# A change to a kernel

A Trainium2 kernel in Tile. Each change is traced through the code before it is run; then its result is given, and at the end why.

## The inputs

From the reference program:

~~~python
D_MODEL = 1024
BATCH = 1
SEQ = 512
DEPTH = 1
N_RET_HEADS = 8
RET_HEAD_DIM = D_MODEL // N_RET_HEADS
RET_WIDTH = N_RET_HEADS * RET_HEAD_DIM
RET_CHUNK = 128
ROPE_BASE = 10000.0
CONV_WIDTH = D_MODEL
CONV_GROUPS = 8
CONV_K = 3
FFN_HIDDEN = -(-8 * D_MODEL // (3 * 256)) * 256
EPS = 1e-6
N_MOD = 6
IN_SPLITS = [RET_WIDTH, RET_WIDTH, RET_WIDTH, RET_WIDTH,
             CONV_WIDTH, CONV_WIDTH, CONV_WIDTH,
             D_MODEL, D_MODEL]
IN_COLS = sum(IN_SPLITS)
N_DIFF_HEADS = 4
DIFF_HEAD_DIM = 64
DIFF_V_DIM = 2 * DIFF_HEAD_DIM
DIFF_WIDTH = N_DIFF_HEADS * DIFF_V_DIM
N_MLSTM_HEADS = 4
MLSTM_QK_DIM = 64
MLSTM_V_DIM = 128
MLSTM_WIDTH = N_MLSTM_HEADS * MLSTM_V_DIM
MIX_WIDTH = DIFF_WIDTH + MLSTM_WIDTH
CONV_WIDTH_2 = 4
CHUNK = 64
Q_BLOCK = 128
D_FF = 4 * D_MODEL
ROPE_THETA = 10000.0
IN_WIDTH = sum(IN_SIZES)
IN_OFFSETS = tuple(int(o) for o in np.cumsum(IN_SIZES)[:-1])
CONV_CH = 2 * N_MLSTM_HEADS * MLSTM_QK_DIM
_drawn_inputs = setup_inputs
def setup_inputs(seed=0):
    out = dict(first_inputs(seed))
    for name, value in second_inputs(seed + 1).items():
        if name != "x":
            out[name + "_2"] = value
    return out
def setup_inputs(seed=0):
    import zlib
    import numpy as np
    out = dict(_drawn_inputs(seed))
    spreads = {}
    factors = {'norm_mix_g': 8.0,
     'norm_ffn_g': 64.0,
     'conv_b_2': 8.0,
     'b_igate_2': 64.0,
     'lambda_k2_2': 6.128,
     'ret_w_out': 3.312}
    for name, (base, spread) in spreads.items():
        noise = np.random.default_rng([zlib.crc32(name.encode()), seed]).standard_normal(out[name].shape)
        drawn = base * np.exp(spread * noise) if base else spread * noise
        out[name] = __import__('jax').numpy.asarray(drawn.astype(out[name].dtype))
    for name, factor in factors.items():
        out[name] = (out[name] * factor).astype(out[name].dtype)
    return out
~~~

## The kernel

This version passes the check below. Parts that the changes do not touch are left out, as marked.

~~~python
import math
from contextlib import ExitStack
import concourse.bass as bass
import concourse.tile as tile
from concourse import mybir
from concourse._compat import with_exitstack
F32 = mybir.dt.float32
F32R = mybir.dt.float32r
I32 = mybir.dt.int32
AF = mybir.ActivationFunctionType
ALU = mybir.AluOpType
AX = mybir.AxisListType
P = 128
S = 512
D = 1024
KT = 8
NCH = 4
EPS = 1e-6
FF1 = 2816
KF1 = FF1 // P
FF2 = 4096
KF2 = FF2 // P
F_SPLIT = 16
W0 = 7
U_SPLIT = 10
DL = dict(
    rp=9.0, ro=6.0, rz=7.0, n1=2.2, n2=1.6, f1=2.5, f2=3.0, f3=2.0, g1=5.0, g2=1.5, g3=15.0, mb=5.0, mp=7.0, mz=9.0,
    d1=4.0, d2=2.0, d3=5.0, d4=5.0, d5=6.0, h1=4.0, h2=2.0, lanes=2, pool=0,
)
BUFS = dict(a=50, b=16, r=4)
TAGS = {n: "b" for n in (
    "dm rp0 rp1 rp2 rq0 rq1 rq2 roc rz ry md0 md1 md2 mp0 mp1 mp2 msq mnz mnt de dsq dp0 dp1 dp2 doc dnz scA scB "
    "s2q s3q s4q saq sbq r3s").split()}
TAGS.update({n: "r" for n in "qa qs ka ks dqa dqs dka dks cc u t0 modt mu mt fs ut xsq".split()})
PBUFS = dict(ps=4, pb=4)
PTAGS = {n: "pb" for n in (
    "cs xt rs0 rs1 rs2 rot ro rzt s2s s3s s4s sas sbs rfb rab r2b r3b r4b gb gg ge gm mb ms0 ms1 ms2 mo0 mo1 mzt "
    "ds dt dot do dzt").split()}
LAM_INIT = 0.8 - 0.6 * math.exp(-0.3 * 0)
AW = 520
V_NMG, V_NFG, V_FNG, V_PRE, V_POST, V_MLP = 0, 8, 16, 24, 32, 40
V_CW = 48
V_ADB = 72
V_CW2 = 120
V_CB2 = 136
V_DN = 140
V_MN = 141
V_N = 145
R_LAM, R_BI, R_BF = 0, 256, 260
R_N = 264
M_SHM, M_SCM, M_GTM, M_SHF, M_SCF, M_GTF = 0, 8, 16, 24, 32, 40
ADA_ORDER = [s for k in range(KT) for s in (M_SHM + k, M_SCM + k)] + [M_GTM + k for k in range(KT)]
ADA_ORDER += [s for k in range(KT) for s in (M_SHF + k, M_SCF + k)] + [M_GTF + k for k in range(KT)]
def _units():
    u = [("w0", k, W0 * P) for k in range(KT)]
    n = 0
    def main(count):
        nonlocal n
        u.extend(("ws", n + i, 1024) for i in range(count))
        n += count
    main(18 + 4 * 8 - 1 + 8 * 4 + 8)
    main(2 * KF1 + KF1)
    main(4)
    u.extend(("wm", i, 1040) for i in range(4))
    main(8 + 4 + 4 + 8 + 32 + 32)
    return u, n
@with_exitstack
def two_blocks_kernel(ctx: ExitStack, tc: tile.TileContext, args: dict, out: bass.AP, taps=None):
    nc = tc.nc
    taps = taps or {}
    const = ctx.enter_context(tc.tile_pool(name="const", bufs=1))
    pr = ctx.enter_context(tc.tile_pool(name="raw", bufs=6))
    pw = ctx.enter_context(tc.tile_pool(name="w", bufs=4))
    pa = ctx.enter_context(tc.tile_pool(name="a", bufs=1))
    pt = ctx.enter_context(tc.tile_pool(name="t", bufs=2))
    pp = ctx.enter_context(tc.tile_pool(name="ps", bufs=4, space=bass.MemoryType.PSUM))
    def A(name, dt=F32, w=S, tag=None):
        tag = tag or TAGS.get(name, "a")
        return pa.tile([P, AW], dt, tag=tag, name=name, bufs=BUFS[tag])[:, 0:w]
    def AR(name, w=S, tag=None):
        tag = tag or TAGS.get(name, "a")
        return A(name + "h", F32R, w, tag), A(name + "l", F32R, w, tag)
    def PS(name, tag=None):
        tag = tag or PTAGS.get(name, "ps")
        return pp.tile([P, S], F32, tag=tag, name=name, bufs=PBUFS[tag])
    def tap(name, ap):
        if name in taps:
            nc.sync.dma_start(out=taps[name], in_=ap)
    clock = [0.0]
    tasks = []
    def cost(n, passes=1):
        clock[0] += passes * max(n / 2.4 + 2.5, 107.0) / 1000.0
    def spawn(gen, delay=0.0):
        tasks.append([clock[0] + delay, gen])
        return tasks[-1]
    def advance(t):
        try:
            t[0] = clock[0] + next(t[1])
        except StopIteration:
            tasks.remove(t)
    def tick():
        for t in tasks:
            if t[0] <= clock[0]:
                advance(t)
                return
    waiting = []
    def queue(gen):
        def run():
            yield from gen
            lanes[0] -= 1
            start()
        waiting.append(run())
        start()
    lanes = [0]
    def start():
        while waiting and lanes[0] < DL["lanes"]:
            lanes[0] += 1
            spawn(waiting.pop(0))
    def finish(*which):
        while True:
            left = [t for t in tasks if not which or t in which]
            if not left:
                return
            t = min(left, key=lambda t: t[0])
            clock[0] = max(clock[0], t[0])
            advance(t)
    def mm3(o, a, b, first, last):
        cost(b[0].free_size(), 3)
        nc.tensor.matmul(o, a[0], b[0], start=first, stop=False)
        nc.tensor.matmul(o, a[0], b[1], start=False, stop=False)
        nc.tensor.matmul(o, a[1], b[0], start=False, stop=last)
    def split_hi(dst, src, scale=None, bias=None):
        kw = {}
        if scale is not None:
            kw["scale"] = scale
        if bias is not None:
            kw["bias"] = bias
        nc.scalar.activation(out=dst[0], in_=src, func=AF.Identity if kw else AF.Copy, **kw)
    def split_lo(dst, src, scale=None, bias=None, eng=None):
        if scale is None and bias is None:
            (eng or nc.vector).tensor_tensor(out=dst[1], in0=src, in1=dst[0], op=ALU.subtract)
        else:
            assert scale is None or bias is None
            nc.vector.scalar_tensor_tensor(
                out=dst[1], in0=src, scalar=bias if scale is None else scale, in1=dst[0],
                op0=ALU.add if scale is None else ALU.mult, op1=ALU.subtract,
            )
    def split(dst, src, scale=None, bias=None):
        split_hi(dst, src, scale, bias)
        split_lo(dst, src, scale, bias)
    units, _ = _units()
    raws, parts = {}, {}
    state = {"raw": 0, "hi": 0, "lo": 0, "next": 0, "ahead": 0, "pool": 0}
    SPLIT_AHEAD = 3
    def emit_raw(upto):
        while state["raw"] < min(upto, len(units)):
            i = state["raw"]
            name, idx, w = units[i]
            raws[i] = pr.tile([P, 1040], F32, tag="raw", name="raw")[:, 0:w]
            nc.sync.dma_start(out=raws[i], in_=args[name][idx])
            state["raw"] += 1
    def emit_hi(upto):
        while state["hi"] < min(upto, len(units)):
            i = state["hi"]
            emit_raw(i + 1)
            w = units[i][2]
            hi = pw.tile([P, 1040], F32R, tag="wh", name="wh")[:, 0:w]
            lo = pw.tile([P, 1040], F32R, tag="wl", name="wl")[:, 0:w]
            parts[i] = (hi, lo)
            split_hi(parts[i], raws[i])
            state["hi"] += 1
    def emit_lo(upto):
        while state["lo"] < min(upto, len(units)):
            i = state["lo"]
            emit_hi(i + 1)
            pool = state["pool"] and i % state["pool"] == 0
            split_lo(parts[i], raws.pop(i), eng=nc.gpsimd if pool else nc.vector)
            state["lo"] += 1
    def wnext(a, b, held=0):
        n = state["next"]
        state["next"] += 1
        ahead = state["ahead"]
        emit_hi(n + 1 + max(ahead - held, 0))
        emit_lo(n + max(ahead - max(held, 1) + 1, 1))
        hi, lo = parts.pop(n)
        return hi.rearrange("p (a b) -> p a b", a=a), lo.rearrange("p (a b) -> p a b", a=a)
    def proj_fm(o, act):
        h, l = wnext(KT, P)
        for k in range(KT):
            mm3(o, (h[:, k, :], l[:, k, :]), act[k], k == 0, k == KT - 1)
            tick()
    crow = pr.tile([P, 1040], F32, tag="raw", name="crow")[0:1, 0:D]
    nc.sync.dma_start(out=crow, in_=args["c"])
    vec = const.tile([P, V_N], F32, name="vec")
    nc.sync.dma_start(out=vec, in_=args["vec"])
    ident = const.tile([P, P], F32, name="ident")
    nc.sync.dma_start(out=ident, in_=args["ident"])
    ones = const.tile([P, P], F32, name="ones")
    nc.gpsimd.memset(ones, 1.0)
    mhalf = const.tile([P, 16], F32, name="mhalf")
    nc.gpsimd.memset(mhalf, -0.5)
    halfpi = const.tile([P, 1], F32, name="halfpi")
    nc.gpsimd.memset(halfpi, math.pi / 2)
    mod = const.tile([P, 48], F32, name="mod")
    gm = const.tile([P, 48], F32, name="gm")
    def small(name, w, dt=F32):
        return pt.tile([P, 8], dt, tag=name, name=name)[:, 0:w]
    def rstd(name, ssum, w, n=D):
        v = small(name + "v", w)
        nc.vector.tensor_scalar(out=v, in0=ssum, scalar1=1.0 / n, scalar2=EPS, op0=ALU.mult, op1=ALU.add)
        r = small(name + "r", w)
        nc.gpsimd.tensor_tensor(out=r, in0=v, in1=mhalf[:, 0:w], op=ALU.pow)
        return r
    ALL = slice(0, S)
    HALF = (slice(0, 256), slice(256, 512))
    class SumSq:
        def __init__(self, name, eng):
            self.name, self.eng, self.acc, self.last = name, eng, None, None
        def add(self, m, src, sl=ALL, scale=None):
            kw = {} if scale is None else {"scale": scale}
            q = {0: self.acc, KT - 1: self.last}.get(m)
            if q is None:
                q = A(self.name + "q")
                if m == 0:
                    self.acc = q
                elif m == KT - 1:
                    self.last = q
            nc.scalar.activation(out=q[:, sl], in_=src, func=AF.Square, **kw)
            if 0 < m < KT - 1:
                self.eng.tensor_tensor(out=self.acc[:, sl], in0=self.acc[:, sl], in1=q[:, sl], op=ALU.add)
        def done(self, chunks=range(NCH)):
            ps = PS(self.name + "s")
            for i, j in enumerate(chunks):
                c = slice(j * P, (j + 1) * P)
                nc.tensor.matmul(ps[:, i : i + 1], self.acc[:, c], ones[:, 0:1], start=True, stop=False)
                nc.tensor.matmul(ps[:, i : i + 1], self.last[:, c], ones[:, 0:1], start=False, stop=True)
                cost(1, 4)
            return ps[:, 0 : len(chunks)]
    def bcast_ps(name, r, n=NCH):
        ps = PS(name + "b")
        for j in range(n):
            nc.tensor.matmul(ps[:, j * P : (j + 1) * P], r[:, j : j + 1].to_broadcast([P, P]), ident, start=True, stop=True)
            cost(P, 2)
        return ps[:, 0 : n * P]
    def bcast(name, r):
        b = A(name + "b")
        nc.scalar.activation(out=b, in_=bcast_ps(name, r), func=AF.Copy)
        return b
    nc.scalar.activation(out=crow, in_=crow, func=AF.Silu)
    onesr = const.tile([1, P], F32R, name="onesr")
    nc.scalar.activation(out=onesr, in_=ones[0:1, :], func=AF.Copy)
    crs = [(A("ch", F32R)[0:1], A("cl", F32R)[0:1]) for _ in range(2)]
    cs = pr.tile([P, 1040], F32, tag="raw", name="cs")[:, 0:D]
    for j in range(2):
        split(crs[j], crow[:, j * S : (j + 1) * S])
        ps = PS("cs")
        for i in range(2):
# ... lines 258 to 260 left out
    def ada(count):
        for _ in range(count):
# ... lines 263 to 266 left out
            t = pr.tile([P, 1040], F32, tag="raw", name="adaw")[:, 0:D]
# ... lines 268 to 284 left out
    def part(t, sl):
        return tuple(x[:, sl] for x in t)
# ... lines 287 to 291 left out
    def lagged(n, first, second, lag=2):
        for i in range(n + lag):
            if i < n:
                first(i)
            if i >= lag:
                second(i - lag)
    xsq = A("xsq")
    xr_ = [None] * NCH
    def chunk_rstd(j):
        s2 = small("xs2", 2)
        for g in range(2):
            nc.scalar.activation(out=xsq, in_=xtm[j][g], func=AF.Square, accum_out=s2[:, g : g + 1])
        s1 = small("xs1", 1)
        nc.vector.tensor_tensor(out=s1, in0=s2[:, 0:1], in1=s2[:, 1:2], op=ALU.add)
        xr_[j] = rstd("r1", s1, 1)
    def chunk_scale(j):
        for g in range(2):
            nc.vector.tensor_scalar(out=xtm[j][g], in0=xtm[j][g], scalar1=xr_[j], scalar2=None, op0=ALU.mult)
    def x_transposed(k):
        xt = PS("xt")
        for j in range(NCH):
            nc.tensor.transpose(xt[:, j * P : (j + 1) * P], xtm[j][k // 4][:, (k % 4) * P : (k % 4 + 1) * P], ident)
        return xt
# ... lines 315 to 337 left out
    freq = const.tile([P, 1], F32, name="freq")
# ... lines 339 to 341 left out
    rowv = const.tile([P, R_N], F32, name="rowv")
# ... lines 343 to 362 left out
        ps = []
# ... lines 364 to 389 left out
    def rope_pair(name, src, cos, sin, blk):
        a = A(name + "a")
        nc.vector.tensor_tensor(out=a, in0=src, in1=cos, op=ALU.mult)
        sw = A(name + "s")
        for p0 in range(0, P, 2 * blk):
            nc.scalar.activation(out=sw[p0 : p0 + blk], in_=src[p0 + blk : p0 + 2 * blk], func=AF.Copy)
            nc.scalar.activation(out=sw[p0 + blk : p0 + 2 * blk], in_=src[p0 : p0 + blk], func=AF.Copy)
        nc.vector.tensor_tensor(out=sw, in0=sw, in1=sin, op=ALU.mult)
        nc.vector.tensor_tensor(out=a, in0=a, in1=sw, op=ALU.add)
        o = AR(name)
        split(o, a)
        return o
    def proj_tm(act, e, n=256):
        w = [wnext(4, n, i) for i in range(2)]
        for j in range(NCH):
            for k in range(KT):
                wh, wl = w[k // 4]
                a = tuple(t[:, j * P : (j + 1) * P] for t in act[k])
                mm3(e[j], a, (wh[:, k % 4, :], wl[:, k % 4, :]), k == 0, k == KT - 1)
                if k % 2:
                    tick()
    yret = [None] * KT
    def scores_t(name, q, k):
        b0, b1, b2 = PS(name + "0"), PS(name + "1"), PS(name + "2")
        view = {0: b0, 1: b1[:, 0:384], 3: b1[:, 384:512], 2: b2[:, 0:256]}
        for n in (0, 1, 3, 2):
            kc = tuple(t[:, n * P : (n + 1) * P] for t in k)
            qc = tuple(t[:, n * P : S] for t in q)
            mm3(view[n], kc, qc, True, True)
        return view
    def transposed(name, z):
        zt = PS(name)
        for i in range(NCH):
            nc.tensor.transpose(zt[:, i * P : (i + 1) * P], z[:, i * P : (i + 1) * P], ident)
            cost(P)
        return zt
    def retention(hd, q, k, v, sg):
# ... lines 427 to 432 left out
        for n, dst, src in ((0, p0, t0), (1, None, None), (3, p1, t1), (2, p2, t2)):
            nc.vector.tensor_tensor(out=tv[n], in0=sc[n], in1=dm[:, 0 : S - n * P], op=ALU.mult)
            if dst is not None:
                split(dst, src)
        pv = {0: p0, 1: tuple(t[:, 0:384] for t in p1), 3: tuple(t[:, 384:512] for t in p1), 2: p2}
        yield DL["rp"]
# ... lines 439 to 445 left out
        st = pt.tile([P, NCH, 6], F32, tag="st", name="st")
        mv = pt.tile([P, NCH, 2], F32, tag="mv", name="mv")
# ... lines 448 to 461 left out
        yret[hd] = AR("yr")
        split(yret[hd], y)
    def v_out(e2):
        vt = []
        for b in e2:
            t = AR("v")
            split(t, b)
            vt.append(t)
        return [
            [tuple(t[:, (n % 2) * 256 + hd * P : (n % 2) * 256 + (hd + 1) * P] for t in vt[n // 2]) for n in range(NCH)]
            for hd in range(2)
        ]
# ... lines 474 to 496 left out
    def merge_b(m):
        t = []
        for _ in range(2):
            p_ = PS("g")
            proj_fm(p_, h)
            s_ = A("sgm")
            nc.scalar.activation(out=s_, in_=p_, func=AF.Sigmoid)
            t.append(s_)
        yb = PS("yb")
        proj_fm(yb, cv)
        nc.vector.tensor_tensor(out=t[1], in0=yb, in1=t[1], op=ALU.mult)
        gates[m] = t
    def merge_a(m):
        ya = PS("ya")
        proj_fm(ya, yret)
        t = gates.pop(m)
        nc.vector.tensor_tensor(out=t[0], in0=ya, in1=t[0], op=ALU.mult)
        nc.vector.tensor_tensor(out=t[0], in0=t[0], in1=t[1], op=ALU.add)
        merged[m] = AR("mg", tag="b" if 2 * m + 2 <= BUFS["b"] - 2 else "a")
        split(merged[m], t[0])
    state["pool"] = 0
    for m in range(KT):
        t = AR("cv")
        split(t, cv[m])
        cv[m] = t
    merge_b(0)
# ... lines 523 to 530 left out
    def halves_last(acts, lastk, n_m, evac, ssq, chain):
        w = [wnext(KT, P, i) for i in range(2)]
        for hf in range(2):
            b = PS("hl")
            for i in range(2):
                o = b[:, i * 256 : (i + 1) * 256]
                for n, k in enumerate(lastk):
                    mm3(o, (w[i][0][:, k, :], w[i][1][:, k, :]), part(acts[k], HALF[hf]), n == 0, n == KT - 1)
                    tick()
                evac(6 + i, o, HALF[hf])
            spawn(chain(hf))
    def norm_chain(name, ssq, then):
        def chain(hf):
            yield DL["n1"]
            s_ = ssq.done(range(2 * hf, 2 * hf + 2))
            r = rstd(name, s_, 2)
            yield DL["n2"]
            then(hf, bcast_ps(name, r, 2), r)
        return chain
    def first_tiles(outs, acts):
        w = [wnext(KT, P, i) for i in range(len(outs))]
        for hf in range(2):
            while tasks and len(tasks) > 1 - hf:
                finish(tasks[0])
            for k in range(KT):
                for o, (wh, wl) in zip(outs, w):
                    mm3(o[:, HALF[hf]], (wh[:, k, :], wl[:, k, :]), part(acts[k], HALF[hf]), k == 0, k == KT - 1)
                tick()
# ... lines 559 to 564 left out
    def mix_evac(m, p_, sl):
        nc.vector.scalar_tensor_tensor(
            out=x1[m][:, sl], in0=p_, scalar=mod[:, M_GTM + m : M_GTM + m + 1], in1=x1[m][:, sl],
            op0=ALU.mult, op1=ALU.add,
        )
        ss.add(m, x1[m][:, sl], sl)
# ... lines 571 to 578 left out
        def scaled(k):
            t[k] = A("modt", w=256)
            nc.vector.scalar_tensor_tensor(
                out=t[k], in0=x1[k][:, sl], scalar=gm[:, M_SCF + k : M_SCF + k + 1], in1=rb, op0=ALU.mult, op1=ALU.mult
            )
            split_hi(part(h[k], sl), t[k], bias=mod[:, M_SHF + k : M_SHF + k + 1])
        def low(k):
            split_lo(part(h[k], sl), t[k], bias=mod[:, M_SHF + k : M_SHF + k + 1])
            t[k] = None
# ... lines 588 to 591 left out
    def ftag(i):
        return "b" if i < BUFS["b"] - 2 else "a"
    def ffn_out(m, pg, pu):
        t = A("fs", tag="r" if m < F_SPLIT else ftag(F_SPLIT + m))
        nc.scalar.activation(out=t, in_=pg, func=AF.Silu)
        nc.vector.tensor_tensor(out=t, in0=pu, in1=t, op=ALU.mult)
        if m < F_SPLIT:
            o = AR("f", tag=ftag(2 * m))
            split(o, t)
            f.append(o)
        else:
            f.append(t)
    ps = [PS("fg"), PS("fu"), PS("fg")]
# ... lines 605 to 615 left out
    g12 = const.tile([P, KT], F32, name="g12")
# ... lines 617 to 620 left out
    for m in range(KT):
        p_ = PS("dn")
        for k in range(KF1):
# ... lines 624 to 626 left out
            if m == 0 and k + 4 < KF1 and k + 4 >= F_SPLIT:
                t = f[k + 4]
                f[k + 4] = AR("f")
                split(f[k + 4], t)
            mm3(p_, (w[0][:, i % 8, :], w[1][:, i % 8, :]), f[k], k == 0, k == KF1 - 1)
        nc.vector.scalar_tensor_tensor(
            out=x1[m], in0=p_, scalar=mod[:, M_GTF + m : M_GTF + m + 1], in1=x1[m], op0=ALU.mult, op1=ALU.add
        )
        hh = AR("h3")
        split(hh, x1[m], scale=g12[:, m : m + 1])
        h.append(hh)
        ssa.add(m, x1[m])
        ssb.add(m, x1[m], scale=vec[:, V_FNG + m : V_FNG + m + 1])
    del f
    rtm = const.tile([P, NCH], F32, name="rtm")
# ... lines 642 to 667 left out
    def mqk_evac(m, p_):
# ... lines 669 to 679 left out
        o = AR("mqk")
        split(o, t0)
        mqk.append(o)
    ps = []
# ... lines 684 to 694 left out
    gate = const.tile([P, 2, NCH, 4], F32, name="gate")
    for g in range(2):
        vb = [PS("mv", "pb" if g else "ps") for _ in range(NCH)]
        proj_tm(h, [b[:, 0:260] for b in vb], n=260)
        for j in range(NCH):
# ... lines 700 to 705 left out
            )
            split((hi[:, :, 0:P], lo), vb[j][:, 0:256].rearrange("p (h e) -> p h e", h=2), scale=r)
            nc.scalar.activation(
                out=hi[:, :, P : P + 2], in_=ones[:, 0:4].rearrange("p (h e) -> p h e", h=2), func=AF.Copy
            )
    def g16(name):
        return const.tile([P, 16], F32, name=name)
    gi = gate[:, 0].rearrange("p a b -> p (a b)")
    gf = gate[:, 1].rearrange("p a b -> p (a b)")
    gb = const.tile([P, 32], F32, name="gb")
    gem = g16("gem")
    gbias = const.tile([P, NCH, NCH, 4], F32, name="gbias")
    mneg = A("mneg")[0:4]
    def gate_chain():
# ... lines 720 to 733 left out
        tri = const.tile([P, P], F32, name="tri")
# ... lines 735 to 748 left out
        gg = const.tile([4, NCH], F32, name="gg")
# ... lines 750 to 765 left out
        carry = const.tile([4, NCH], F32, name="carry")
# ... lines 767 to 774 left out
        nc.vector.tensor_scalar(out=mneg, in0=sB, scalar1=-1.0, scalar2=None, op0=ALU.mult)
        split(mn, mneg)
        for K in range(NCH):
            nc.vector.tensor_copy(gbias[:, K, K, :], ge[:, 4 * K : 4 * K + 4])
# ... lines 779 to 812 left out
    def mlstm(hd):
# ... lines 814 to 836 left out
        for K, dst, src in ((0, p0, d0), (1, None, None), (3, p1, d1), (2, p2, d2)):
# ... lines 838 to 840 left out
            if dst is not None:
                split(dst, src)
        pv = {0: p0, 1: tuple(t[:, 0:384] for t in p1), 3: tuple(t[:, 384:512] for t in p1), 2: p2}
        yield DL["mp"]
# ... lines 845 to 876 left out
    lam = const.tile([P, 4], F32, name="lam")
    lscr = const.tile([P, 64], F32, name="lscr")
# ... lines 879 to 888 left out
    dng = const.tile([P, 1], F32, name="dng")
    nc.vector.tensor_scalar(out=dng, in0=vec[:, V_DN : V_DN + 1], scalar1=1.0 - LAM_INIT, scalar2=None, op0=ALU.mult)
    cmask = const.tile([P, P], F32, name="cmask")
# ... lines 892 to 895 left out
    def diff(hd, q, k, v):
# ... lines 897 to 899 left out
        def probs(i):
# ... lines 901 to 905 left out
            for cpt in range(2):
                rows = slice(cpt * 64, cpt * 64 + 64)
                sc = PS("ds")
                mm3(
                    sc[:, 0:n], tuple(t[rows, i * P : n] for t in q), tuple(t[rows, 0:n] for t in k), True, True
# ... lines 911 to 932 left out
        for i in range(NCH):
# ... lines 934 to 936 left out
            yield DL["d2"]
            tp = PS("dt")
            for j in range(i + 1):
                nc.tensor.transpose(tp[:, j * P : (j + 1) * P], es[i][:, j * P : (j + 1) * P], ident)
                cost(P)
            for j in range(i + 1):
                split(part(pv[j], slice((i - j) * P, (i - j + 1) * P)), tp[:, j * P : (j + 1) * P])
        yield DL["d3"]
        ot = PS("dot")
        for n in range(NCH):
            mm3(ot[:, n * P : S], v[n], pv[n], n == 0, n == NCH - 1)
        oc = A("doc")
        nc.scalar.activation(out=oc, in_=ot, func=AF.Copy)
        yield DL["d4"]
        o = transposed("do", oc)
        for i in range(NCH):
            nc.scalar.activation(
# ... lines 954 to 958 left out
        omix[hd] = AR("om")
        split(omix[hd], transposed("dzt", z), scale=dng)
    dv = []
    def dqk_proj():
        res = []
        for nm in ("dq", "dk"):
            p_ = PS(nm)
            proj_fm(p_, h)
            res.append(rope_pair(nm, p_, cos2, sin2, 32))
        return res
    def dv_proj():
# ... lines 970 to 972 left out
        for b in range(2):
            t = AR("dvt")
            for c in range(2):
                cs_ = slice(c * 256, (c + 1) * 256)
                split(tuple(x[:, cs_] for x in t), vb[b][:, cs_], scale=rtm[:, 2 * b + c : 2 * b + c + 1])
            vt.append(t)
        for hd in range(2):
# ... lines 980 to 1003 left out
    for hd in range(4):
        nc.vector.tensor_tensor(out=mo[hd], in0=mo[hd], in1=mz[hd], op=ALU.mult)
        omix[4 + hd] = AR("om")
        split(omix[4 + hd], mo[hd])
    state["pool"] = 0
    ss = SumSq("s3", nc.gpsimd)
    ss4 = SumSq("s4", nc.gpsimd)
    mixed = [A("mix") for m in range(KT)]
    def wo_evac(m, p_, sl):
        nc.scalar.activation(out=mixed[m][:, sl], in_=p_, func=AF.Identity, scale=vec[:, V_POST + m : V_POST + m + 1])
        ss.add(m, p_, sl)
# ... lines 1015 to 1025 left out
        def first(m):
            nc.gpsimd.tensor_tensor(out=mixed[m][:, sl], in0=mixed[m][:, sl], in1=rs, op=ALU.mult)
            nc.vector.tensor_tensor(out=mixed[m][:, sl], in0=mixed[m][:, sl], in1=x1[m][:, sl], op=ALU.add)
            split_hi(part(h[m], sl), x2[m][:, sl], scale=vec[:, V_MLP + m : V_MLP + m + 1])
# ... lines 1030 to 1037 left out
    def r4_chain():
        yield DL["h1"]
        s_ = ss4.done()
        r = rstd("r4", s_, NCH)
        yield DL["h2"]
        nc.scalar.activation(out=r4b, in_=bcast_ps("r4", r), func=AF.Copy)
    x2t = [[None, None] for _ in range(NCH)]
    def x2_transpose(j, g):
        tp = PS("xt")
        for i in range(4):
            nc.tensor.transpose(tp[:, i * P : (i + 1) * P], x2[4 * g + i][:, j * P : (j + 1) * P], ident)
            cost(P)
        t = A("x2t")
        nc.scalar.activation(out=t, in_=tp, func=AF.Copy)
        x2t[j][g] = t
    u = []
    def up_evac(m, p_):
        t = A("ut", tag="r" if m < U_SPLIT else "a")
        nc.vector.tensor_tensor(out=t, in0=p_, in1=r4b, op=ALU.mult)
        nc.vector.scalar_tensor_tensor(out=t, in0=t, scalar=0.0, in1=t, op0=ALU.max, op1=ALU.mult)
        if m < U_SPLIT:
            o = AR("u", tag=ftag(2 * m))
            split(o, t)
            u.append(o)
        else:
            u.append(t)
# ... lines 1064 to 1085 left out
    def down(j, k, uk, w):
        for g in range(2):
            mm3(
                acc[j][g], tuple(t[:, j * P : (j + 1) * P] for t in uk),
                tuple(t[:, g * S : (g + 1) * S] for t in w), k == 0, k == KF2 - 1,
            )
    TAIL = 3
    tail = []
    for k in range(KF2):
        i = k + 3
        if U_SPLIT <= i < KF2:
            t = u[i]
            u[i] = AR("us")
            split(u[i], t)
        uk = u[k]
        u[k] = None
        wh, wl = wnext(1, D, max(k - (KF2 - TAIL), 0))
# ... lines 1103 to 1125 left out
def _f32(v):
    import numpy as np
    return np.float32(v)
_OUT = ((S, D), "float32")
def _arrays(inputs):
    import numpy as np
    g = {n: np.asarray(a) for n, a in inputs.items()}
    def col(a, n):
        return a.reshape(n, P).T
    def fm(w, m):
        kt = w.shape[0] // P
        return w.reshape(kt, P, -1)[:, :, m * P : (m + 1) * P].transpose(1, 0, 2).reshape(P, kt * P)
    def tm(w, c0):
        t = w[:, c0 : c0 + 256].reshape(KT, P, 256)
        return [t[4 * i : 4 * i + 4].transpose(1, 0, 2).reshape(P, 1024) for i in range(2)]
# ... lines 1141 to 1149 left out
    tiles = [t for m in range(2) for t in (c0 + m, u0 + m, b0 + m)] + [g0]
# ... lines 1151 to 1172 left out
    def dqk(m):
        return [fm(w_in2, m), fm(w_in2, 4 + m)]
# ... lines 1175 to 1208 left out
    out["cos2"] = np.tile(np.cos(ang), (4, 1)).astype(f32)
    out["sin2"] = np.tile(np.concatenate([-np.sin(ang), np.sin(ang)]), (2, 1)).astype(f32)
    out["ident"] = np.eye(P, dtype=f32)
    return {n: np.ascontiguousarray(a) for n, a in out.items()}
def kernel(**inputs):
# ... lines 1214 to 1218 left out
    args = {
        n: nc.dram_tensor(f"in_{n}", a.shape, mybir.dt.from_np(a.dtype), kind="ExternalInput").ap()
        for n, a in arrays.items()
    }
    out = nc.dram_tensor("out_0_dram", _OUT[0], mybir.dt.from_np(np.dtype(_OUT[1])), kind="ExternalOutput").ap()
# ... lines 1224 to 1228 left out
~~~

## The check

Each version is built for the chip and then run in the instruction-level simulator with its race detector on. The run must end, and the outputs must be finite and agree with the reference within bounds. A version can fail by a data race, a semaphore race, a deadlock, NaN or inf, wrong values, a read of memory that it has not written, or a refusal by the build. The simulator fills memory that was never written with NaN and refuses most reads of bytes that still belong to an earlier tile. Tile gives a tile its slot at its first write; tiles of one tag take their slots in the order in which the code first writes them, while other ready work may be reordered; a deadlock over slots is found when the kernel is built.

## Change 1, to the kernel above

~~~diff
--- before.py
+++ after.py
@@ -27,7 +27,7 @@
     rp=9.0, ro=6.0, rz=7.0, n1=2.2, n2=1.6, f1=2.5, f2=3.0, f3=2.0, g1=5.0, g2=1.5, g3=15.0, mb=5.0, mp=7.0, mz=9.0,
     d1=4.0, d2=2.0, d3=5.0, d4=5.0, d5=6.0, h1=4.0, h2=2.0, lanes=2, pool=0,
 )
-BUFS = dict(a=50, b=16, r=4)
+BUFS = dict(a=48, b=18, r=4)
 TAGS = {n: "b" for n in (
     "dm rp0 rp1 rp2 rq0 rq1 rq2 roc rz ry md0 md1 md2 mp0 mp1 mp2 msq mnz mnt de dsq dp0 dp1 dp2 doc dnz scA scB "
     "s2q s3q s4q saq sbq r3s").split()}
@@ -35,7 +35,7 @@
 PBUFS = dict(ps=4, pb=4)
 PTAGS = {n: "pb" for n in (
     "cs xt rs0 rs1 rs2 rot ro rzt s2s s3s s4s sas sbs rfb rab r2b r3b r4b gb gg ge gm mb ms0 ms1 ms2 mo0 mo1 mzt "
-    "ds dt dot do dzt").split()}
+    "ds dt dot do dzt yb ya").split()}
 LAM_INIT = 0.8 - 0.6 * math.exp(-0.3 * 0)
 AW = 520
 V_NMG, V_NFG, V_FNG, V_PRE, V_POST, V_MLP = 0, 8, 16, 24, 32, 40
~~~

### Trace

1. Diff, hunk by hunk.
- `BUFS`: tag "a" goes from 50 to 48 slots and tag "b" from 16 to 18; "r" stays at 4. `ftag` and the tag choice in `merge_a` read `BUFS["b"]`, so they move too.
- `PTAGS`: the PSUM tiles `yb` and `ya` go from tag "ps" to tag "pb". Both tags have 4 banks.

2. Space. `A` makes tiles of 520 four-byte words, 2080 bytes per partition. 50+16+4 = 70 before and 48+18+4 = 70 after. SBUF use is unchanged, and PSUM stays at 4+4 = 8 banks. The build has no new reason to run out of room.

3. Does the new PSUM tag break an operand rule or reuse order? `yb` is written by `proj_fm(yb, cv)` and read by one `nc.vector.tensor_tensor`; `ya` is the same with `yret`. Each is a whole bank, and `mm3` starts with `start=first`. Retention tiles `rs0..rzt` share "pb". Each such tile has its reader in its own chain, so a bank comes back once that reader runs. VectorE takes one PSUM input here, `in0`, with `in1` in SBUF, which suits the Trainium skill's PSUM page. Tile orders the reuse, so this hunk alone shows no race.

4. FFN under the new counts. `o = AR("f", tag=ftag(2 * m))`: `ftag` gives "b" below 18-2 = 16, so m = 0..7 take 16 "b" slots, against 14 before. m = 8..15 take 16 "a" slots, against 18. For m = 16..21, `ftag(F_SPLIT + m)` is called with at least 32, giving "a": 6 tiles. With 16 for `h` and 8 for `x1`, "a" holds 46 of 48, against 48 of 50. The two-slot margin is kept.

5. MLP. `AR("u", tag=ftag(2 * m))` for m < 10: 16 tiles in "b" and 4 in "a", against 14 and 6. This phase also gives back the two "a" slots. Its left-out lines need no guess for that difference.

6. Merge phase, "b" side. `tag="b" if 2 * m + 2 <= BUFS["b"] - 2 else "a"`: m = 0 gives 2 <= 16; m = 3 gives 8 <= 16; m = 7 gives 16 <= 16. All eight pairs are now in "b", 16 of 18. Before, m = 7 gave 16 <= 14, false, so only `merged[7]` was in "a". Does that return two "a" slots throughout the phase? It returns them only at m = 7, the end. The first trips have the same "a" demand as before.

7. "a" demand at the first merge. `cv[m] = t` from `AR("cv")`: 8 pairs, 16 slots, since "cv" is not in `TAGS`. `yret[hd] = AR("yr")`: "yr" is not in `TAGS` (the listed name is "ry"), so 16 slots. `h` is 8 hi/lo pairs used by `proj_fm(p_, h)`; the line that makes them is left out. "b" could not hold them: at 16 slots it also took pairs of `merged` while `h` was still needed. "r" has 4. So `h` is 16 in "a". Sum: 48.

8. Gates. `s_ = A("sgm")` runs twice per `merge_b`; "sgm" is not in `TAGS`, so it takes two "a" slots, held in `gates[m]` until `merge_a(m)`. The demand is 48+2 = 50, exactly the old size. The new size is 48.

9. Can the wait clear by something being freed? `h` and `cv` are read by every later `merge_b` to m = 7, and `yret` by every `merge_a` to m = 7. `merge_a(0)` needs `proj_fm(ya, yret)` over all eight heads and `gates.pop(0)`. If `gates[0]` is written before the last head, the last `yr` pair finds 16+16+14+2 = 48 slots taken and waits for `merge_a(0)`, which needs that pair. If `yr` comes first, the `sgm` writes wait, and a slot of `h` or `yret` is freed only by later merges.

10. Does leaving results in PSUM bridge it, as for a last tile? For m = 7 yes: both `g` banks can wait while the last matmuls release `h`. For m = 0 no. The "ps" tag has 4 banks, and the gates of seven further merges would all have to stay pending. The order of merges in the left-out lines after `merge_b(0)` does not alter this: any order holds `h`, `cv`, all of `yret` and one gate pair together.

11. Weighing. The FFN and MLP moves balance, and the PSUM retag closes. The merge phase loses two "a" slots and regains them only at m = 7. The forecast is a slot cycle between the `sgm`/`yr` first writes and the merges that would release slots, found when the kernel is built. The remaining doubt is the left-out origin of `h` and the merge order.

Verdict before the run: it deadlocks (chance of passing: 12 in 100).

### Result

The version deadlocked.

~~~text
DeadlockException: Deadlock detected!
Tile yrh_3643 (needed by I-3645, InstActivation from kernel.py::138) is waiting for a slot of tag 'a' of pool 'a' (bufs=48); all of that tag's slots are held by cvh_3395, cvh_3399, cvh_3403, cvh_3407, cvh_3411, cvh_3415, cvh_3419, cvh_3423, cvl_3396, cvl_3400, cvl_3404, cvl_3408, cvl_3412, cvl_3416, cvl_3420, cvl_3424, hh_142, hh_144, hh_146, hh_148, hh_150, hh_152, hh_154, hh_156, hl_143, hl_145, hl_147, hl_149, hl_151, hl_153, hl_155, hl_157, sgm_3505, sgm_3553, yrh_1834, yrh_2053, yrh_2379, yrh_2597, yrh_2923, yrh_3141, yrh_3489, yrl_1835, yrl_2054, yrl_2380, yrl_2598, yrl_2924, yrl_3142, y [cut]
Tile wh_3858 (needed by I-3860, InstActivation from kernel.py::138) is waiting for a slot of tag 'wh' (without tag= or offset=, a tile's tag is its name) of pool 'w' (bufs=4); all of that tag's slots are held by wh_3614, wh_3760, wh_3793, wh_3826.
Tile raw_4061 (needed by I-4062, InstDMACopy from kernel.py::160) is waiting for a slot of tag 'raw' (without tag= or offset=, a tile's tag is its name) of pool 'raw' (bufs=6); all of that tag's slots are held by raw_3856, raw_3893, raw_3926, raw_3959, raw_3991, raw_4028.
Tile g_3892 (needed by I-3899, InstMatmult from kernel.py::129) is waiting for a slot of tag 'ps' of pool 'ps' (bufs=4); all of that tag's slots are held by g_3611, g_3655, g_3757, g_3790.
If the tiles on a line above must be live at the same time, raise bufs= for their tag or give some of them another tag.
  line 1224, in kernel: with tile.TileContext(nc) as tc:
~~~

## Trying a fix

Steps 7 to 9 found it: `yrh_3643` waits on tag "a", bufs=48, held by `hh`/`hl` (16), `cvh`/`cvl` (16), seven `yr` pairs (14, list cut) and `sgm_3505`, `sgm_3553`. A repair must take the two gate tiles out of "a"; "b" received the moved slots.

~~~diff
--- before.py
+++ after.py
@@ -31,5 +31,5 @@
 TAGS = {n: "b" for n in (
     "dm rp0 rp1 rp2 rq0 rq1 rq2 roc rz ry md0 md1 md2 mp0 mp1 mp2 msq mnz mnt de dsq dp0 dp1 dp2 doc dnz scA scB "
-    "s2q s3q s4q saq sbq r3s").split()}
+    "s2q s3q s4q saq sbq r3s sgm").split()}
 TAGS.update({n: "r" for n in "qa qs ka ks dqa dqs dka dks cc u t0 modt mu mt fs ut xsq".split()})
 PBUFS = dict(ps=4, pb=4)
~~~

With `sgm` in "b", "a" needs 16+16+16 = 48 of 48 and the last `yr` pair fits. "b" holds at most 16 `merged` slots and the last gate pair, 18 of 18; during the last retention head the first gate pair takes just the two added slots. The total stays 70. The risk is a later phase, such as the mLSTM and diff heads in part left out, whose "a" demand may also have needed 49 or 50 slots and was hidden by this deadlock. Chance of passing: 62 in 100.

The patched version deadlocked.

~~~text
DeadlockException: Deadlock detected!
Tile mnl_7898 (needed by I-8054, InstTensorTensor from kernel.py::141) is waiting for a slot of tag 'a' of pool 'a' (bufs=48); all of that tag's slots are held by cos2_7401, dqh_7991, dql_7992, h3h_6734, h3h_6828, h3h_6924, h3h_7014, h3h_7110, h3h_7206, h3h_7302, h3h_7392, h3l_6735, h3l_6829, h3l_6925, h3l_7015, h3l_7111, h3l_7207, h3l_7303, h3l_7393, mneg_7896, mnh_7897, mqkh_7522, mqkh_7535, mqkh_7581, mqkh_7627, mqkl_7523, mqkl_7536, mqkl_7582, mqkl_7628, mvh_7631, mvh_7633, mvh_7635, mvh_7637, mvl_7632, mvl_7634, mvl_7636, mvl_7638, rfb_7460, sel_7899, sin2_7402, xr_4604, xr_4606, xr_4608, [cut]
Tile ms2_8296 (needed by I-8306, InstMatmult from kernel.py::129) is waiting for a slot of tag 'pb' of pool 'ps' (bufs=4); all of that tag's slots are held by mb_8212, mb_8238, ms0_8294, ms1_8295.
[cut]
~~~

### A second try, on top of the first

The first fault is gone: no `yr` or `sgm` tile waits. The fault that it hid is in the mLSTM phase. `mnl_7898` waits on tag "a", bufs=48. Its line lists `h3` 16, `mqk` 8, `mv` 8, the `dq` pair, `mneg`, `mnh`, `sel`, `rfb`, `cos2` and `sin2`: 40. It is cut inside the `xr` names; 8 of these, likely `x1`, make 48. `mnl` is a 49th, and the `dk` pair of `dqk_proj` follows. `a=48` set this off; "b" has the two slots. A repair must move two tiles that last through this phase. `cos2` serves every `dqk_proj`, and `rfb`, from `bcast`, likely serves the late gate projections. Both are made after the second-block norm sums, when `f` leaves "b". Moving only the `mn` pair would help for less time.

~~~diff
--- before.py
+++ after.py
@@ -31,5 +31,5 @@
 TAGS = {n: "b" for n in (
     "dm rp0 rp1 rp2 rq0 rq1 rq2 roc rz ry md0 md1 md2 mp0 mp1 mp2 msq mnz mnt de dsq dp0 dp1 dp2 doc dnz scA scB "
-    "s2q s3q s4q saq sbq r3s sgm").split()}
+    "s2q s3q s4q saq sbq r3s sgm rfb cos2").split()}
 TAGS.update({n: "r" for n in "qa qs ka ks dqa dqs dka dks cc u t0 modt mu mt fs ut xsq".split()})
 PBUFS = dict(ps=4, pb=4)
~~~

At the reported point "a" drops to 46, so `mnl` makes 47 and later `dk` writes meet the same room as with 50 slots. The mLSTM and diff scratch in "b" keeps 16 beside the two moved tiles, and the total stays 70. The risks are that left-out lines give `cos2` an explicit tag, and that "a" is short again after `cos2` or `rfb` is last read, since those lifetimes rest on left-out lines. Chance of passing: 66 in 100.

The patched version passed the check.

The run confirms that the two retags together let the build finish and the values agree; the patched version was not run on a chip. It cures the fault for the check and keeps both hunks of the change. It gives up "b" room: `sgm`, then `rfb` and `cos2`, share it with scratch tiles. The second try guessed at left-out lines for `cos2` and for the later use of `rfb`; no run tested either name alone. Both tries say that a repair "must" move certain tiles, which is too strong: moving other tiles of "a" that are live at the shortage could also make room.

## Why change 1 failed

The rule that decides the case comes from the stated behaviour of Tile: a first write waits until a slot of its tag is free, and it is a deadlock when that slot can be freed only by work that needs the waiting tile. Before the change, 50 slots of tag "a" met the merge phase's 50 exactly.

The same rule gives the second fault. In the mLSTM and diff phase the rotary tables, the norm broadcast, the gate rows and the projected operands live beside `h` and the `xr` tiles, likely `x1`. They too need more than 48 slots, and the two slots that the change took had covered this. The build stops at the first of the two, so the later shortage shows only once the merge phase has room.

The `yb ya` retag takes no slot of tag "a", whose shortage heads both messages, so it is not the cause.

On a chip. The build stops while the instructions are being ordered, so no program exists and nothing reaches a chip.

The trace in hindsight. The forecast was right and by the right cause. Steps 7 to 9 decided it, and their sum of 50 against 48 holds. Recounted, step 4's 46 of 48, step 5's 16 and 4, and step 6's m = 3 and m = 7 tests hold for the printed lines. Step 7 inferred the place of `h` because its making is left out; the message settles it. Step 9 left open whether `sgm` or the last `yr` comes first; `sgm` did. The trace counted the FFN, MLP and merge phases but not the mLSTM and diff phase, where the first try's run showed a second shortage. The patched version keeps 48 and 18, so the FFN and MLP phases have now run with those counts.

To carry over. When a change moves slots between tags, add up, for each phase, the tiles of the shrunken tag that must be live together, and check whether the tile that would wait is itself needed to free a slot. Go on to the later phases after the first shortage, since a deadlock hides those behind it.
